# A change to a kernel

A Trainium2 kernel in raw Bass. Each change is traced through the code before it is run; then its result is given, and at the end why.

## The inputs

From the reference program:

~~~python
D_MODEL = 2048
BATCH = 1
SEQ = 256
DEPTH = 1
DEC_BATCH = 8
DEC_SEQ = 4
PAST_LEN = 2048
PAGE_SIZE = 128
D_A = D_MODEL
H_A = 8
DH_A = D_A // H_A
D_B = D_MODEL
G_B = 8
CHUNK = 128
CONV_W = 4
EPS = 1e-6
COLUMN_SPLITS = (("q", D_A), ("k", D_A), ("v", D_A), ("o", D_A), ("za", D_A),
                 ("ig", H_A), ("fg", H_A),
                 ("u", D_B), ("vb", D_B), ("zb", D_B),
                 ("ga", D_MODEL), ("gb", D_MODEL))
kernel_name = "hybrid_mlstm_gmlp_gated_decode_step"
_drawn_inputs = setup_inputs
def setup_inputs(seed: int = 0) -> dict:
    key = jax.random.key(seed)
    ks = jax.random.split(key, 24)
    f32 = jnp.float32
    nrm = lambda k, s, sc: (jax.random.normal(k, s, f32) * sc)
    n_cols = _n_cols()
    return {
        "x_prompt": nrm(ks[0], (BATCH, SEQ, D_MODEL), 1.0),
        "x_sample": nrm(ks[1], (DEC_BATCH, DEC_SEQ, D_MODEL), 1.0),
        "state_mlstm_C": nrm(ks[2], (DEC_BATCH, H_A, DH_A, DH_A), DH_A ** -0.5),
        "state_mlstm_n": nrm(ks[3], (DEC_BATCH, H_A, DH_A), DH_A ** -0.5),
        "state_mlstm_m": nrm(ks[4], (DEC_BATCH, H_A), 1.0),
        "state_conv_qk": nrm(ks[5], (DEC_BATCH, CONV_W - 1, 2 * D_A), 1.0),
        "g_pre": 1.0 + nrm(ks[6], (D_MODEL,), 0.05),
        "w_in": nrm(ks[7], (D_MODEL, n_cols), D_MODEL ** -0.5),
        "b_ig": nrm(ks[8], (H_A,), 0.1),
        "b_fg": jnp.linspace(3.0, 6.0, H_A, dtype=f32) + nrm(ks[9], (H_A,), 0.1),
        "w_conv": nrm(ks[10], (CONV_W, 2 * D_A), CONV_W ** -0.5),
        "b_conv": nrm(ks[11], (2 * D_A,), 0.02),
        "g_head": 1.0 + nrm(ks[12], (H_A, DH_A), 0.05),
        "ln_g": 1.0 + nrm(ks[13], (D_B,), 0.05),
        "ln_b": nrm(ks[14], (D_B,), 0.02),
        "w_s": nrm(ks[15], (G_B, CHUNK, CHUNK), 0.5 * CHUNK ** -0.5),
        "b_s": 1.0 + nrm(ks[16], (G_B, CHUNK), 0.1),
        "w_pa": nrm(ks[17], (D_A, D_MODEL), D_A ** -0.5),
        "w_pb": nrm(ks[18], (D_B, D_MODEL), D_B ** -0.5),
        "w_out": nrm(ks[19], (D_MODEL, D_MODEL), D_MODEL ** -0.5),
        "g_post": 1.0 + nrm(ks[20], (D_MODEL,), 0.05),
    }
def setup_inputs(seed=0):
    import zlib
    import numpy as np
    out = dict(_drawn_inputs(seed))
    spreads = {}
    factors = {'g_head': 3.454, 'ln_b': 2.792}
    for name, (base, spread) in spreads.items():
        noise = np.random.default_rng([zlib.crc32(name.encode()), seed]).standard_normal(out[name].shape)
        drawn = base * np.exp(spread * noise) if base else spread * noise
        out[name] = __import__('jax').numpy.asarray(drawn.astype(out[name].dtype))
    for name, factor in factors.items():
        out[name] = (out[name] * factor).astype(out[name].dtype)
    return out
~~~

## The kernel

This version passes the check below. Parts that the changes do not touch are left out, as marked.

~~~python
import concourse.bass as bass
from concourse import mybir
F32 = mybir.dt.float32
F32R = mybir.dt.float32r
ALU = mybir.AluOpType
ACT = mybir.ActivationFunctionType
ds = bass.ds
P = 128
D = 2048
KT = D // P
HEADS, DH = 8, 256
GROUPS = 8
TP, NB, TS = 256, 8, 4
S = NB * TS
T = TP + S
PW = 256
CK = 4
# ... lines 18 to 23 left out
HALVES = (slice(0, D // 2), slice(D // 2, D))
QUARTERS = tuple(slice(c, c + D // 4) for c in range(0, D, D // 4))
# ... lines 26 to 32 left out
Q_AT = 12
OWN_ROW = 12
def q_window(b):
    at = Q_AT + S * b - (16 * (b % 2) + OWN_ROW)
# ... lines 37 to 40 left out
EPS = 1e-6
# ... lines 42 to 47 left out
V0, G0, MB0, H0, MA0, O0 = 0, 8, 24, 40, 80, 96
# ... lines 49 to 51 left out
    def __init__(self, eng, sem, before=0):
        self.eng, self.sem, self.before, self.n = eng, sem, before, 0
# ... lines 54 to 57 left out
def build(nc, x_prompt, x_sample, state_C, state_n, state_m, state_conv, g_pre, w_in, b_ig, b_fg,
# ... lines 59 to 62 left out
    class Area:
        def __init__(self, start):
            self.at = start
        def __call__(self, name, shape, dt=F32):
            n = 4
            for s in shape[1:]:
                n *= s
            t = nc.alloc_sbuf_tensor_at(name, shape, dt, offset=self.at)
            self.at += (n + 31) // 32 * 32
            assert self.at <= limit, (name, self.at, limit)
            return t
# ... lines 74 to 81 stand in the diff
    wlo = fixed("wlo", [P, CHUNKS, CK, PW], F32R)
    ident = fixed("ident", [P, P])
    keep_w = fixed("keep_w", [P, P + S])
# ... lines 85 to 90 left out
    par0 = fixed("par0", [P, P])
    par1 = fixed("par1", [P, 64])
    ghh = fixed("ghh", [P, 16])
    rstd = fixed("rstd", [P, 3])
    stat = fixed("stat", [P, 3])
    xpart = fixed("xpart", [P, 3])
    gq = fixed("gq", [P, 3, 96])
    rows_h = fixed("rows_h", [P, 2 * T + S])
    dec_bc = fixed("dec_bc", [P, HEADS * NB])
    nacc = fixed("nacc", [P, 2, NB + 1, HEADS])
# ... lines 101 to 129 stand in the diff
    blk01 = b("blk01", [S, S])
# ... lines 131 to 137 stand in the diff
    bg = g("bg", [HEADS, 2])
    m0 = g("m0", [HEADS, NB])
# ... lines 140 to 142 left out
    gi = g("gi", [HEADS, T])
    gf = g("gf", [HEADS, T])
# ... lines 145 to 153 left out
    gqs = g("gqs", [96, T])
    gqs4 = g("gqs4", [96, P])
# ... lines 156 to 161 stand in the diff
    part = a("part", [P, 2, T])
    part_d = nc.dram_tensor("part_d", (8, P, 2 * T), F32)
    after_part = a.at
# ... lines 165 to 218 left out
    ps = nc.alloc_psum_tensor("ps", [P, 8, 512], F32)
    def sem(name):
        return nc.alloc_semaphore(name)
# ... lines 222 to 236 stand in the diff
        "gw_hi", "gw_lo", "g_mm", "g_dve", "g_act_in", "g_act"))
    g_rows, g_t, g_set, ws_t, ws_set, v_var, v_rstd, m_out = (sem(n) for n in (
        "g_rows", "g_t", "g_set", "ws_t", "ws_set", "v_var", "v_rstd", "m_out"))
# ... lines 240 to 251 left out
        sem(n) for n in ("kt_t", "kt_ev", "kvs_t", "kvs_ev", "vt_t", "vt_ev", "num_mm", "den_step", "r_set",
                         "sq_set", "var_set", "rs_set", "f_set"))
    h_set, ht_t, z_set, gate_set, yf_set, ya_hi, cp_mm, cp_ev, nn_ev, cs_mm, cs_ev = (
        sem(n) for n in ("h_set", "ht_t", "z_set", "gate_set", "yf_set", "ya_hi", "cp_mm", "cp_ev",
                         "nn_ev", "cs_mm", "cs_ev"))
    n_cols, tiles_set, role_step = sem("n_cols"), sem("tiles_set"), sem("role_step")
    inter_mm = sem("inter_mm")
    ya_lo, st_lo, kv4_set = sem("ya_lo"), sem("st_lo"), sem("kv4_set")
    block_in, block_turned = [sem("block_in0"), sem("block_in1")], sem("block_turned")
# ... lines 261 to 267 stand in the diff
        "x_again", "g_post_in", "o_sq", "osq_set", "o_var", "o_rstd", "y_set", "y_out"))
    def chunked(w):
        return w.rearrange("(c k p) n -> c p k n", k=CK, p=P)
    w_in_v, w_pa_v, w_pb_v, w_out_v = (chunked(w) for w in (w_in, w_pa, w_pb, w_out))
    xp_v = x_prompt.rearrange("o (n p) d -> p (o n) d", p=P)
    xs_v = x_sample.rearrange("b t d -> (b t) d")
# ... lines 274 to 281 left out
    def x_bank(k):
        return 2 + k % 6
    def of_c(b):
# ... lines 285 to 294 stand in the diff
                b = STATE_ORDER[n]
                for g in range(4):
                    sp.dma_start(Xb[rows_of(g), b].rearrange("s j k r -> s j (k r)"),
                                   C_blocks[:, b, ds(h, 1), :, 64 * g:64 * g + 64].squeeze(1)
                                   ).then_inc(block_in[n // 4], 16)
        def load_pair(pair, w, col, first=False, blocks=None):
            for c in range(CHUNKS):
                if not first:
# ... lines 303 to 308 stand in the diff
                        sp.wait_ge(yg_lo, GROUPS)
                        sp.wait_ge(vr_out, 32 * GROUPS)
                        sp.wait_ge(tt_set, GROUPS)
                        sp.nop(nofuse=True)
                    load_blocks(h, (b + c,))
        load_pair(V0, w_in_v, COL_VB, first=True)
# ... lines 315 to 330 left out
        sp.wait_ge(chunk_done, 4 * O0)
        sp.dma_start(gpost[:], g_post.partition_broadcast(P)).then_inc(g_post_in, 16)
        with sp.Fori(2, 8) as i:
            load_pair(O0 + i, w_out_v, PW * i)
        sp.dma_start(xres[:, 0:2, :], xp_v).then_inc(x_again, 16)
        for q in range(4):
            sp.dma_start(xres[S * q:S * q + S, 2, 0:SQ], xs_v[:, SQ * q:SQ * q + SQ]).then_inc(x_again, 16)
        y_rows = (y_prompt[0, 0:P, :], y_prompt[0, P:TP, :])
        ys_v = y_sample.rearrange("b t d -> (b t) d")
        sp.wait_ge(y_smp, 1)
        for q in range(4):
            sp.dma_start(ys_v[:, SQ * q:SQ * q + SQ], otok[S * q:S * q + S, 2, 0:SQ]).then_inc(y_out, 16)
        for k, (n, t, cols) in enumerate(Y_PARTS):
            sp.wait_ge(y_set, k + 1)
            sp.dma_start(y_rows[t][:, cols], otok[0:n, t, cols]).then_inc(y_out, 16)
        sp.wait_ge(y_out, 16 * (4 + len(Y_PARTS)))
    @block.tensor
    def _(pe):
        def chunk(pair, c, slot, free, mh_, ml_, pieces=None):
            pe.wait_ge(lo_ready, 4 * pair + (c + 1))
            if c == 0 and free is not None:
                pe.wait_ge(slot_free[slot], free)
            for kk in range(CK):
                k = CK * c + kk
                if pieces is not None:
                    pieces(k)
                for j in range(2):
                    out = ps[:, 2 * slot + j, 0:T]
                    cols = slice(P * j, P * j + P)
                    nc.tensor.matmul(out, whi[:, c, kk, cols], mh_[:, k, :], start=(k == 0), stop=False)
                    nc.tensor.matmul(out, whi[:, c, kk, cols], ml_[:, k, :], start=False, stop=False)
                    last = nc.tensor.matmul(out, wlo[:, c, kk, cols], mh_[:, k, :], start=False,
                                            stop=(k == KT - 1))
            last.then_inc(chunk_done, 1)
        def turn(out_bank, src, j):
            for t in range(2):
                pe.transpose(ps[:, out_bank, PW * t + P * j:PW * t + P * j + P],
                             src[:, j, P * t:P * t + P], ident[:])
            return pe.transpose(ps[0:S, out_bank + 1, P * j:P * j + P], src[:, j, TP:T], ident[:])
        def idle_run(n):
# ... lines 371 to 398 stand in the diff
            pe.wait_ge(w_sp_in, 32)
            for q in range(GROUPS):
                last = pe.transpose(ps[:, 6 + q // 4, P * (q % 4):P * (q % 4) + P], wsn[:, q, :], ident[:])
# ... lines 402 to 417 left out
        def turn_v(s, pair, reused=True):
# ... lines 419 to 421 left out
            for j in range(2):
                for t in range(2):
                    pe.transpose(ps[:, 4 + 2 * s, PW * t + P * j:PW * t + P * j + P],
# ... lines 425 to 462 stand in the diff
                    turn_v(1, 7)
                if c == (3 if first else 2):
# ... lines 465 to 470 stand in the diff
                        cols = slice(P * j, P * j + P)
                        for t in range(2):
                            nc.tensor.matmul(ps[:, 4 + j, P * t:P * t + P], vn[:, t, cols],
# ... lines 474 to 479 left out
        g_body(0, first=True)
# ... lines 481 to 598 left out
        def turn_half(j):
# ... lines 600 to 604 left out
            pe.transpose(ps[:, bank + 1, 0:P], vf_o[:, 1, j, TP:TP + P], ident[:]).then_inc(o_turn[j], 1)
        def last_chunk():
# ... lines 607 to 621 left out
            pe.wait_ge(same_set, 2)
# ... lines 623 to 629 left out
        def o_body(i, first=False, second=False, last_=False):
# ... lines 631 to 647 left out
        o_body(0, first=True)
        o_body(1, second=True)
# ... lines 650 to 652 left out
    def _(act):
        def split_hi(pair, c, first=False):
            act.wait_ge(raw_landed[c], 16 * pair + 16)
            if not first:
                act.wait_ge(chunk_done, 4 * pair - 3 + c)
# ... lines 658 to 709 stand in the diff
                    act.wait_ge(tok_t, 2 * i + s - 1)
                nc.scalar.activation(vf[:, s, 0:2 * TP].rearrange("p (j t) -> p j t", j=2),
                                     results(s)[:, :, 0:TP], ACT.Copy)
                nc.scalar.activation(vf[:, s, 2 * TP:].rearrange("p (j t) -> p j t", j=2),
                                     results(s)[:, :, TP:T], ACT.Copy).then_inc(vf_set, 1)
                act.wait_ge(vf_set, 2 * i + s + 1)
                act.sem_inc(slot_free[s], 1)
        v_body(0, first=True)
        v_body(1, second=True)
        with act.Fori(2, 4) as i:
            v_body(i)
# ... lines 721 to 727 stand in the diff
                split_hi(G0 + 2 + 2 * i, c)
            nc.scalar.activation(zs_g[:], results(1), ACT.Silu).then_inc(slot_free[1], 1)
            act.wait_ge(yg_ready, i + 1)
            nc.scalar.activation(yh[:, ds(2 * i, 2), :], yf_g[:], ACT.Copy).then_inc(yg_hi, 1)
        g_body(0, first=True)
        with act.Fori(1, GROUPS) as i:
            g_body(i)
        with act.Fori(0, 8) as i:
# ... lines 736 to 739 left out
            nc.scalar.activation(tg[:], results(0), ACT.Tanh, scale=0.5).then_inc(slot_free[0], 1)
            for c in range(CHUNKS):
                split_hi(MB0 + 2 + 2 * i, c)
        def to_padded(j, slot, done):
            nc.scalar.activation(xp[:, j:j + 2, HIST:XPS], ps[:, 2 * slot:2 * slot + 2, 0:TP],
                                 ACT.Copy).then_inc(done, 1)
# ... lines 746 to 757 left out
        with act.Fori(0, HEADS) as h:
# ... lines 759 to 783 left out
            for c in range(CHUNKS):
                split_hi(H0 + 4 + 5 * h, c)
                if c == 1:
                    act.wait_ge(kt_t, h + 1)
                    nc.scalar.activation(ktok[:, 0, :], ps[:, 6, 0:DH], ACT.Identity,
                                         scale=gq[:, 0, ds(h + 64, 1)])
                    nc.scalar.activation(ktok[:, 1, :], ps[:, 6, DH:2 * DH], ACT.Identity,
                                         scale=gq[:, 1, ds(h + 64, 1)]).then_inc(kt_ev, 1)
                if c == 2:
                    act.wait_ge(kvs_t, h + 1)
                    nc.scalar.activation(kst[:], ps[:, 5, 0:DH], ACT.Identity, scale=gq[:, 2, ds(h + 64, 1)])
                    for par in range(2):
                        nc.scalar.activation(vm[:, par, :], ps[:, 5, DH:2 * DH], ACT.Identity,
                                             scale=v_sign[:, par:par + 1])
                    nc.scalar.activation(vtok_h[:, 2, 0:DH], ps[:, 5, DH:2 * DH], ACT.Identity,
                                         scale=v_first[:]).then_inc(kvs_ev, 1)
            act.wait_ge(nn_ev, h + 1)
            nc.scalar.activation(og[:], results(1), ACT.Tanh, scale=0.5).then_inc(slot_free[1], 1)
            for c in range(CHUNKS):
# ... lines 803 to 815 left out
                if c == 1:
                    act.wait_ge(r_set, h + 1)
                    for t, (n, bank) in enumerate(((P, 6), (P, 7), (S, 4))):
                        nc.scalar.activation(hb[0:n, t, :], ps[0:n, bank, 0:DH], ACT.Square,
                                             scale=r3[0:n, t:t + 1],
                                             accum_out=q3[0:n, t:t + 1]).then_inc(sq_set, 1)
                if c == 2:
# ... lines 823 to 826 left out
                    for j in range(2):
                        last = nc.scalar.activation(hb[rows_of(j), 2, 0:P], ps[0:S, 4, P * j:P * j + P], ACT.Identity,
                                                    scale=f3[0:S, 2:3])
# ... lines 830 to 833 left out
        with act.Fori(0, 8) as i:
# ... lines 835 to 842 left out
            nc.scalar.activation(mh[:, ds(2 * i, 2), :], sm[:], ACT.Copy, scale=0.5).then_inc(ma_hi, 1)
        def squares(s, pair):
            act.wait_ge(otok_t, pair + 1)
            for t in range(2):
                nc.scalar.activation(squared[:, t, :], ps[:, 4 + 2 * s, PW * t:PW * t + PW], ACT.Square,
                                     accum_out=osq[:, t, pair:pair + 1])
            nc.scalar.activation(squared[0:2 * S, 2, 0:P], ps[0:2 * S, 5 + 2 * s, 0:P], ACT.Square,
                                 accum_out=osq[0:2 * S, 2, pair:pair + 1]).then_inc(o_sq, 1)
        def o_body(i, first=False, second=False, last=False):
            for s in range(2):
# ... lines 853 to 859 left out
                if last and s == 1:
# ... lines 861 to 867 left out
                    for t, (rows, bank, at) in enumerate(((every, 6, 0), (every, 6, P), (smp, 7, 0))):
                        nc.scalar.activation(squared[rows, t, 0:P], ps[rows, bank, at:at + P], ACT.Square,
                                             accum_out=osq[rows, t, 7:8]).then_inc(sq_half, 1)
                    act.wait_ge(chunk_done, 4 * PAIRS)
                    nc.scalar.activation(sqf[:, 0:TP], ps[:, 3, 0:TP], ACT.Square).then_inc(sq_f, 1)
# ... lines 873 to 877 left out
                nc.scalar.activation(vf_o[:, s, 0, TP:TP + 2 * S].rearrange("p (j t) -> p j t", j=2),
                                     results(s)[:, :, TP:T], ACT.Copy).then_inc(of_set, 1)
# ... lines 880 to 882 left out
        o_body(0, first=True)
        o_body(1)
        o_body(2)
        o_body(3, last=True)
    @block.vector
    def _(dve):
        def split_lo(pair, c):
            dve.wait_ge(hi_ready, 4 * pair + c + 1)
            nc.vector.tensor_tensor(wlo[:, c], raw[:, c], whi[:, c].bitcast(F32),
                                    ALU.subtract).then_inc(lo_ready, 1)
        def bc(ap, axis, shape):
# ... lines 894 to 934 stand in the diff
                                    wg2[:, :, 32 * j:32 * j + 8].bitcast(F32),
                                    ALU.subtract).then_inc(gw_lo, 1)
        nc.vector.memset(mv[:], 1.0).then_inc(v_var, 1)
        step = Steps(dve, g_dve)
        smp = lambda t: t[:, TP:T].rearrange("p (b t) -> p b t", t=TS)
        def gates_a():
            dve.wait_ge(g_mm, 1)
            dve.wait_ge(gb_in, 64)
            nc.vector.tensor_copy(gi[:], ps[0:8, 4, 0:T])
            step(nc.vector.tensor_copy(gf[:], ps[32:40, 4, 0:T]))
# ... lines 945 to 950 stand in the diff
            dve.wait_ge(g_act, 2)
            step(nc.vector.scalar_tensor_tensor(glf[:], gf[:], 0.0, gln[:], ALU.min, ALU.subtract))
            step(nc.vector.tensor_tensor_scan(gbc[:], r01[:], glf[:], 0.0, ALU.mult, ALU.add))
# ... lines 954 to 972 left out
        def gates_c():
# ... lines 974 to 986 left out
        def gates_d():
# ... lines 988 to 994 left out
            step(last)
# ... lines 996 to 1001 stand in the diff
            nc.vector.tensor_copy(rep4[0:TS, 0:S].rearrange("p (b t) -> p b t", t=TS),
                                  bc(ident[0:TS, 0:TS], 1, [TS, NB, TS]))
# ... lines 1004 to 1007 left out
        def w_s_blocks():
# ... lines 1009 to 1013 left out
        def from_turned(s, pair, col):
# ... lines 1015 to 1020 left out
                last = nc.vector.bn_stats(vstat[:, t, ds(pair, 1), :], ps[:, b, PW * t:PW * t + PW])
# ... lines 1022 to 1039 stand in the diff
            dve.wait_ge(v_var, 1)
            for t in range(3):
# ... lines 1042 to 1048 stand in the diff
                split_lo(G0 + 1, 0)
                from_turned(1, 7, 7 * PW)
                layer_norm_stats()
            if not first:
                dve.wait_ge(sp_mm, i)
# ... lines 1054 to 1061 stand in the diff
                n = P if t < 2 else S
                ins = nc.vector.tensor_scalar(vn[0:n, t, :], vtok[0:n, t, col], nmu[0:n, t:t + 1],
# ... lines 1064 to 1068 left out
            nc.vector.tensor_tensor(vn[0:S, 2, :], vn[0:S, 2, :], lnb[0:S, col], ALU.add).then_inc(vn_ready, 1)
            for c in range(1 if first else 0, CHUNKS):
                split_lo(G0 + 1 + 2 * i, c)
            for c in range(CHUNKS):
                split_lo(G0 + 2 + 2 * i, c)
                if c == 0:
# ... lines 1075 to 1084 left out
                    nc.vector.tensor_tensor(tt_g[:], tt_g[:], uf[:], ALU.mult).then_inc(tt_set, 1)
            dve.wait_ge(slot_free[1], G_USE[1] + i + 1)
            dve.wait_ge(tt_set, i + 1)
            nc.vector.tensor_tensor(yf_g[:], tt_g[:], zs_g[:], ALU.mult).then_inc(yg_ready, 1)
            dve.wait_ge(yg_hi, i + 1)
            nc.vector.tensor_tensor(yl[:, ds(2 * i, 2), :], yf_g[:], yh[:, ds(2 * i, 2), :].bitcast(F32),
                                    ALU.subtract).then_inc(yg_lo, 1)
        g_body(0, first=True)
# ... lines 1093 to 1328 left out
        def from_turned_o(s, pair, col):
# ... lines 1330 to 1333 left out
            smp, at = slice(S * (pair // 2), S * (pair // 2) + S), PW * (pair % 2)
# ... lines 1335 to 1339 left out
        def o_body(i, first=False, last=False):
# ... lines 1341 to 1355 left out
        o_body(0, first=True)
# ... lines 1357 to 1361 left out
        o_body(3, last=True)
# ... lines 1363 to 1373 left out
        nc.vector.tensor_scalar(sqm[:, 0:2], most[:, 0:2], 1.0 / D, EPS, ALU.mult, ALU.add).then_inc(o_most, 1)
# ... lines 1375 to 1389 left out
        nc.vector.scalar_tensor_tensor(otok[:, 2, 0:SQ], otok[:, 2, 0:SQ], rstd[:, 2:3], xres[:, 2, 0:SQ],
                                       ALU.mult, ALU.add).then_inc(y_smp, 1)
# ... lines 1392 to 1395 left out
    def _(pool):
        step = Steps(pool, pool_step)
        step(nc.gpsimd.memset(ident[:], 0.0))
        nc.gpsimd.affine_select(out=ident[:], in_=ident[:], compare_op=ALU.not_equal, fill=1.0, base=0,
                                pattern=[[-1, P]], channel_multiplier=1).then_inc(consts, 1)
# ... lines 1401 to 1424 left out
        for t, v in ((r01, 0.0), (rneg, NEVER)):
# ... lines 1426 to 1433 stand in the diff
            pool.dma_start(m0[:], state_m.rearrange("b h -> h b")).then_inc(gb_in, 16)
        pool.dma_start(nrow[:], state_n.rearrange("b h d -> (b h) d")).then_inc(gb_in, 16)
# ... lines 1436 to 1442 stand in the diff
        select(blk01[:], [[1, S]], 0, -1, 0.0)
        nc.gpsimd.affine_select(out=blk01[:].rearrange("p (b t) -> p b t", t=TS),
                                in_=blk01[:].rearrange("p (b t) -> p b t", t=TS), compare_op=ALU.is_ge,
                                fill=0.0, base=0, pattern=[[-TS, NB], [0, TS]],
                                channel_multiplier=1).then_inc(consts, 1)
        pool.dma_start(wsn[:], w_s.rearrange("g t s -> t g s")).then_inc(w_sp_in, 16)
        pool.dma_start(bsb[:].rearrange("p g t -> p (g t)"), b_s.rearrange("g t -> (g t)").partition_broadcast(P)
# ... lines 1450 to 1461 stand in the diff
            pool.nop(nofuse=True)
            pool.dma_start(vrows_p[0, :, ds(DH * i, DH)], vn[:, 1, :]).then_inc(vr_out, 16)
# ... lines 1464 to 1483 left out
        def load_rows(h):
            pool.dma_start(bcs[:], rows_d[ds(h, 1)].squeeze(0).partition_broadcast(P)).then_inc(bc_in, 16)
        pool.wait_ge(row_out, 16)
        load_rows(0)
        with pool.Fori(0, 8) as i:
            pool.wait_ge(slot_free[1], MB_USE[1] + 1 + i)
            pool.nop(nofuse=True)
            pool.dma_start(part_d[ds(i, 1)].squeeze(0), part[:].rearrange("p j t -> p (j t)")).then_inc(part_out, 16)
            pool.wait_ge(part_out, 16 * i + 16)
            pool.sem_inc(part_free, 1)
        def h_body(h, more=True):
# ... lines 1495 to 1507 left out
            nc.gpsimd.tensor_tensor(rstd[:], stat[:], half[:], ALU.pow).then_inc(rs_set, 1)
# ... lines 1509 to 1563 left out
~~~

## The check

Each version is built for the chip and then run in the instruction-level simulator with its race detector on. The run must end, and the outputs must be finite and agree with the reference within bounds. A version can fail by a data race, a semaphore race, a deadlock, NaN or inf, wrong values, a read of memory that it has not written, or a refusal by the build. The simulator fills memory that was never written with NaN and refuses most reads of bytes that still belong to an earlier tile.

## Change 1, to the kernel above

~~~diff
--- before.py
+++ after.py
@@ -74,8 +74,8 @@
     def moving(at):
         return (at + 63) // 256 * 256 + 192
     fixed = Area(moving(base))
-    xh = fixed("xh", [P, KT, T], F32R)
-    xl = fixed("xl", [P, KT, T], F32R)
+    yh = fixed("yh", [P, KT, T], F32R)
+    yl = fixed("yl", [P, KT, T], F32R)
     fixed = Area((fixed.at + 127) // 128 * 128)
     raw = fixed("raw", [P, CHUNKS, CK, PW])
     whi = fixed("whi", [P, CHUNKS, CK, PW], F32R)
@@ -101,29 +101,22 @@
     nT = fixed("nT", [P, 2, NB * HEADS])
     half = fixed("half", [P, 3])
     yarea = moving(fixed.at)
-    y_ = Area(yarea)
-    yh = y_("yh", [P, KT, T], F32R)
-    yl = y_("yl", [P, KT, T], F32R)
-    phase = y_.at
-    a = Area(phase)
-    xt = a("xt", [P, 3, D])
-    hb0 = a("hb0", [P, 3, D])
-    prow = a("prow", [P, 2, P])
+    x_ = Area(yarea)
+    xh = x_("xh", [P, KT, T], F32R)
+    xl = x_("xl", [P, KT, T], F32R)
+    phase = x_.at
+    rh, rl = yh, yl
+    xt = Area(phase)("xt", [P, 3, D])
     a = Area(phase)
     vtok = a("vtok", [P, 3, D])
     lng = a("lng", [P, D])
     lnb = a("lnb", [P, D])
     wsn = a("wsn", [P, GROUPS, P])
     bsb = a("bsb", [P, GROUPS, P])
-    a = Area(max(a.at, phase + 2 * 3 * D * 4 + 1024 + 64))
+    prow = a("prow", [P, 2, P])
     wsT = a("wsT", [P, GROUPS, P])
     b = Area(a.at)
     vf = b("vf", [P, 2, 2 * T])
-    vn = b("vn", [P, 3, DH])
-    uf = b("uf", [P, 2, T])
-    zs_g = b("zs_g", [P, 2, T])
-    tt_g = b("tt_g", [P, 2, T])
-    yf_g = b("yf_g", [P, 2, T])
     rep4 = b("rep4", [P, P])
     wd = b("wd", [P, GROUPS, S])
     tri01 = b("tri01", [P, P])
@@ -131,7 +124,15 @@
     vstat = b("vstat", [P, 3, 8, 6])
     mv = b("mv", [P, 3, 2])
     nmu = b("nmu", [P, 3])
-    ypost_end = b.at
+    rx = b("rx", [P, 3])
+    rx2 = b("rx2", [P, 3])
+    r_row = b("r_row", [P, T])
+    xT = Area(b.at)("xT", [P, KT, T])
+    vn = b("vn", [P, 3, DH])
+    uf = b("uf", [P, 2, T])
+    zs_g = b("zs_g", [P, 2, T])
+    tt_g = b("tt_g", [P, 2, T])
+    yf_g = b("yf_g", [P, 2, T])
     g = Area(yarea)
     wg = g("wg", [P, KT, 16])
     wg2 = g("wg2", [P, KT, 104], F32R)
@@ -156,6 +157,9 @@
     gdx = g("gdx", [P, HEADS, NB])
     gmn = g("gmn", [HEADS, 1 + NB])
     ones8 = g("ones8", [P, P])
+    g_rows16 = g("g_rows16", [KT, P])
+    g_col = g("g_col", [P, KT])
+    r_diag = g("r_diag", [P, T])
     assert g.at <= phase
     a = Area(phase)
     Xb = a("Xb", [P, NB, 8, 2, 32])
@@ -222,15 +226,15 @@
     raw_landed = [sem(f"raw_landed{c}") for c in range(CHUNKS)]
     hi_ready, lo_ready, chunk_done = sem("hi_ready"), sem("lo_ready"), sem("chunk_done")
     slot_free = [sem("slot0_free"), sem("slot1_free")]
-    x_in, par_in, gin, w_sp_in, ln_in = ([sem(f"x_in{t}") for t in range(3)], sem("par_in"), sem("gin"),
+    x_in, par_in, gin, w_sp_in, ln_in = ([sem(f"x_in{q}") for q in range(4)], sem("par_in"), sem("gin"),
                                          sem("w_sp_in"), sem("ln_in"))
-    x_norm_a, x_in_rest, x_sum = sem("x_norm_a"), sem("x_in_rest"), sem("x_sum")
+    x_smp_in, g_pre_in, x_pad, r_step = (sem(n) for n in ("x_smp_in", "g_pre_in", "x_pad", "r_step"))
     row_out, bc_in, n_step = sem("row_out"), sem("bc_in"), sem("n_step")
     n_turn, n_rows, tt_set = sem("n_turn"), sem("n_rows"), sem("tt_set")
     gw_zero, g_in, table_in = sem("gw_zero"), sem("g_in"), sem("table_in")
     consts, const_v, par_t, par_set = sem("consts"), sem("const_v"), sem("par_t"), sem("par_set")
-    x_sq, x_var, x_rstd, x_norm, x_t, x_hi, x_lo = (sem(n) for n in (
-        "x_sq", "x_var", "x_rstd", "x_norm", "x_t", "x_hi", "x_lo"))
+    x_sq, x_var, x_rstd, x_t, x_ev, x_hi, x_lo = (sem(n) for n in (
+        "x_sq", "x_var", "x_rstd", "x_t", "x_ev", "x_hi", "x_lo"))
     vf_set, tok_t, tok_ev = sem("vf_set"), sem("tok_t"), sem("tok_ev")
     of_set, otok_t, otok_ev = sem("of_set"), sem("otok_t"), sem("otok_ev")
     gw_hi, gw_lo, g_mm, g_dve, g_act_in, g_act = (sem(n) for n in (
@@ -261,7 +265,7 @@
     part_free, part_out, part_in = sem("part_free"), sem("part_out"), sem("part_in")
     cst_out, cp_out, nn_out, cs_out = sem("cst_out"), sem("cp_out"), sem("nn_out"), [sem("cs_out0"), sem("cs_out1")]
     o_half, of_half, o_turn = sem("o_half"), sem("of_half"), [sem("o_turn0"), sem("o_turn1")]
-    y_smp, sq_blk, same_set = sem("y_smp"), sem("sq_blk"), sem("same_set")
+    y_smp, same_set = sem("y_smp"), sem("same_set")
     sq_f, sq_half, sq_sum, o_most = sem("sq_f"), sem("sq_half"), sem("sq_sum"), sem("o_most")
     smp_stats = sem("smp_stats")
     x_again, g_post_in, o_sq, osq_set, o_var, o_rstd, y_set, y_out = (sem(n) for n in (
@@ -285,10 +289,6 @@
         return Yb[:, b // 2, :, 0:DH]
     @block.sync
     def _(sp):
-        sp.dma_start(xt[:, 0, :], xp_v[:, 0, :]).then_inc(x_in[0], 16)
-        sp.dma_start(xt[0:S, 2, :], xs_v).then_inc(x_in[2], 16)
-        sp.dma_start(xt[:, 1, HALVES[0]], xp_v[:, 1, HALVES[0]]).then_inc(x_in[1], 16)
-        sp.dma_start(xt[:, 1, HALVES[1]], xp_v[:, 1, HALVES[1]]).then_inc(x_in_rest, 16)
         C_blocks = state_C.rearrange("b h (j s) k -> s b h j k", s=32)
         def load_blocks(h, bs):
             for n in bs:
@@ -303,6 +303,8 @@
                     sp.wait_ge(lo_ready, 4 * pair - 3 + c)
                     sp.nop(nofuse=True)
                 sp.dma_start(raw[:, c], w[c, :, :, ds(col, PW)]).then_inc(raw_landed[c], 16)
+                if first:
+                    sp.dma_start(xt[:, 0:2, QUARTERS[c]], xp_v[:, :, QUARTERS[c]]).then_inc(x_in[c], 16)
                 if blocks is not None:
                     h, b = blocks
                     if c == 0:
@@ -371,28 +373,37 @@
             for _ in range(n):
                 nc.tensor.matmul(ps[:, 7, 0:P], ident[:], ident[:], start=True, stop=True)
         pe.wait_ge(consts, 1)
-        idle_run(28)
-        pe.wait_ge(par_in, 64)
-        pe.transpose(ps[:, 6, 0:P], prow[:, 0, :], ident[:])
-        pe.transpose(ps[:, 6, P:P + 64], prow[0:64, 1, :], ident[0:64, 0:64]).then_inc(par_t, 1)
-        def turn_x(k0, k1):
-            for k in range(k0, k1):
-                if k % 4 == 0:
-                    pe.wait_ge(x_norm_a, k // 4 + 1)
-                    pe.wait_ge(x_norm, 2 * (k // 4) + 2)
-                if k == 4:
-                    pe.wait_ge(par_set, 1)
-                if k >= 6:
-                    pe.wait_ge(x_lo, k - 5)
-                for t in range(2):
-                    pe.transpose(ps[:, x_bank(k), P * t:P * t + P], hb0[:, t, P * k:P * k + P], ident[:])
-                pe.transpose(ps[:, x_bank(k), TP:TP + P], hb0[:, 2, P * k:P * k + P],
-                             ident[:]).then_inc(x_t, 1)
+        idle_run(6)
+        pe.wait_ge(g_pre_in, 16)
+        pe.transpose(ps[:, 7, 256:256 + KT], g_rows16[:], ident[0:KT, 0:KT]).then_inc(par_t, 1)
+        idle_run(3)
+        def turn_x(k):
+            if k % CK == 0:
+                pe.wait_ge(x_in[k // CK], 16)
+            if k == 0:
+                pe.wait_ge(x_smp_in, 16)
+                pe.wait_ge(x_pad, 1)
+            if k == CK:
+                pe.wait_ge(x_pad, 2)
+            if k == 5:
+                pe.wait_ge(par_set, 1)
+            if k >= 6:
+                pe.wait_ge(x_ev, k - 5)
+            for t in range(3):
+                last = pe.transpose(ps[:, x_bank(k), P * t:P * t + P], xt[:, t, P * k:P * k + P], ident[:])
+            last.then_inc(x_t, 1)
+        def turn_par():
+            pe.wait_ge(par_in, 64)
+            pe.transpose(ps[:, 5, 0:P], prow[:, 0, :], ident[:])
+            pe.transpose(ps[:, 5, P:P + 64], prow[0:64, 1, :], ident[0:64, 0:64]).then_inc(par_t, 1)
+        def r_rows():
+            pe.wait_ge(r_step, 3)
+            nc.tensor.matmul(ps[:, 7, 0:T], ones8[:], r_diag[:], start=True, stop=True).then_inc(par_t, 1)
         def gate_sums():
             pe.wait_ge(gw_lo, 2)
             for k in range(KT):
-                nc.tensor.matmul(ps[0:104, 4, 0:T], wg2[:, k, :], xh[:, k, :], start=(k == 0), stop=False)
-                last = nc.tensor.matmul(ps[0:104, 4, 0:T], wg2[:, k, :], xl[:, k, :], start=False,
+                nc.tensor.matmul(ps[0:104, 4, 0:T], wg2[:, k, :], rh[:, k, :], start=(k == 0), stop=False)
+                last = nc.tensor.matmul(ps[0:104, 4, 0:T], wg2[:, k, :], rl[:, k, :], start=False,
                                         stop=(k == KT - 1))
             last.then_inc(g_mm, 1)
         def turn_w_s():
@@ -425,38 +436,45 @@
                                  vf[:, s, TP * j + P * t:TP * j + P * t + P], ident[:])
             pe.transpose(ps[0:2 * S, 5 + 2 * s, 0:P], vf[:, s, 2 * TP:], ident[:]).then_inc(tok_t, 1)
         def x_piece(k):
-            if 1 <= k <= 10:
-                turn_x(k + 5, k + 6)
+            if k + CK < KT:
+                turn_x(k + CK)
             pe.wait_ge(x_lo, k + 1)
         def v_body(i, first=False, second=False):
             for s in range(2):
                 for c in range(CHUNKS):
-                    chunk(V0 + s + 2 * i, c, s, None if first else i, xh, xl,
+                    chunk(V0 + s + 2 * i, c, s, None if first else i, rh, rl,
                           x_piece if first and s == 0 else None)
                     if first and (s, c) == (0, 3):
                         gate_sums()
                     if first and (s, c) == (1, 0):
+                        turn_par()
                         turn_w_s()
                     if c == 1 and not (first and s == 0):
                         if first:
                             pe.wait_ge(g_in, 1)
+                            pe.wait_ge(par_set, 2)
                         if second and s == 0:
                             pe.wait_ge(ws_set, 3)
+                            pe.wait_ge(r_step, 4)
                         if not (first or second):
                             pe.wait_ge(g_set, 1)
                         turn_v(1 - s, 2 * i + s - 1, reused=not (first or second and s == 0))
                     if first and (s, c) == (1, 2):
                         w_s_corners()
+                    if first and (s, c) == (1, 3):
+                        r_rows()
                     if second and (s, c) == (1, 3):
                         pe.wait_ge(tok_ev, 3)
                         gates()
-        idle_run(11)
-        turn_x(0, 6)
+        for k in range(CK):
+            turn_x(k)
         v_body(0, first=True)
         v_body(1, second=True)
         with pe.Fori(2, 4) as i:
             v_body(i)
         def g_body(i, first=False):
+            if first:
+                pe.wait_ge(x_lo, 2 * KT)
             for c in range(CHUNKS):
                 chunk(G0 + 2 * i, c, 0, G_USE[0] + i, xh, xl)
                 if first and c == 0:
@@ -465,6 +483,7 @@
                     pe.wait_ge(vn_ready, i + 1)
                     if first:
                         pe.wait_ge(tok_ev, 8)
+                        pe.wait_ge(consts, 3)
                     else:
                         pe.wait_ge(sp_used, i)
                     for j in range(2):
@@ -658,52 +677,49 @@
             nc.scalar.activation(whi[:, c], raw[:, c], ACT.Copy).then_inc(hi_ready, 1)
         def results(slot):
             return ps[:, 2 * slot:2 * slot + 2, 0:T]
+        act.dma_start(g_rows16[:], g_pre.rearrange("(n p) -> n p", p=P)).then_inc(g_pre_in, 16)
+        act.dma_start(xt[0:S, 2, :], xs_v).then_inc(x_smp_in, 16)
         act.dma_start(prow[:, 0, :], w_conv.rearrange("j (n p) -> (j n) p", p=P)).then_inc(par_in, 16)
         act.dma_start(prow[0:32, 1, :], b_conv.rearrange("(n p) -> n p", p=P)).then_inc(par_in, 16)
         act.dma_start(prow[32:48, 1, :], g_pre.rearrange("(n p) -> n p", p=P)).then_inc(par_in, 16)
         act.dma_start(prow[48:64, 1, :], g_head.rearrange("h (n p) -> (h n) p", p=P)).then_inc(par_in, 16)
         act.wait_ge(const_v, 1)
-        nc.scalar.activation(hb0[:, 0, 0:1], stat[:, 0:1], ACT.Square).then_inc(table_in, 1)
+        nc.scalar.activation(xpart[:, 0:1], stat[:, 0:1], ACT.Square).then_inc(table_in, 1)
         act.wait_ge(table_in, 1)
-        for t in (0, 2):
-            n = P if t < 2 else S
-            act.wait_ge(x_in[t], 16)
-            nc.scalar.activation(hb0[0:n, t, :], xt[0:n, t, :], ACT.Square,
-                                 accum_out=stat[0:n, t:t + 1]).then_inc(x_sq, 1)
-        act.wait_ge(x_in_rest, 16)
-        nc.scalar.activation(hb0[:, 1, QUARTERS[3]], xt[:, 1, QUARTERS[3]], ACT.Square,
-                             accum_out=xpart[:, 2:3]).then_inc(x_sq, 1)
         split_hi(0, 0, first=True)
-        act.wait_ge(x_rstd, 1)
-        def normalise(q):
-            nc.scalar.activation(hb0[:, 0, QUARTERS[q]], xt[:, 0, QUARTERS[q]], ACT.Identity,
-                                 scale=rstd[:, 0:1]).then_inc(x_norm_a, 1)
-        normalise(0)
-        normalise(1)
         act.wait_ge(par_set, 1)
         for k in range(KT):
-            if k in (4, 6):
-                normalise(k // 2)
             act.wait_ge(x_t, k + 1)
-            nc.scalar.activation(xh[:, k, :], ps[:, x_bank(k), 0:T], ACT.Identity,
-                                 scale=par1[:, 32 + k:33 + k]).then_inc(x_hi, 1)
-            if k % CK == CK - 1 and k < KT - 1:
-                split_hi(0, k // CK + 1, first=True)
+            nc.scalar.activation(xT[:, k, :], ps[:, x_bank(k), 0:T], ACT.Identity,
+                                 scale=g_col[:, k:k + 1]).then_inc(x_ev, 1)
+            if k % CK == 1 and k > CK:
+                split_hi(0, k // CK, first=True)
         act.wait_ge(gin, 16)
         act.wait_ge(gw_zero, 1)
         nc.scalar.activation(wg2[:, :, 0:8], wg[:, :, 0:8], ACT.Copy).then_inc(gw_hi, 1)
         nc.scalar.activation(wg2[:, :, 32:40], wg[:, :, 8:16], ACT.Copy).then_inc(gw_hi, 1)
+        def square_x(t):
+            n = P if t < 2 else S
+            act.wait_ge(x_t, KT)
+            nc.scalar.activation(xt[0:n, t, :], xt[0:n, t, :], ACT.Square,
+                                 accum_out=stat[0:n, t:t + 1]).then_inc(x_sq, 1)
         def v_body(i, first=False, second=False):
             for s in range(2):
                 pair = V0 + s + 2 * i
                 for c in range(CHUNKS):
                     split_hi(pair + 1, c)
-                    if first and (s, c) == (1, 1):
+                    if first and s == 0 and c < 3:
+                        square_x(c)
+                    if not (first or second):
+                        k = 8 * i - 16 + 4 * s + c
+                        act.wait_ge(x_ev, KT + k + 1)
+                        nc.scalar.activation(xh[:, ds(k, 1), :], xT[:, ds(k, 1), :], ACT.Copy).then_inc(x_hi, 1)
+                    if second and (s, c) == (0, 1):
                         act.wait_ge(g_act_in, 1)
                         nc.scalar.activation(gln[:], gab[:], ACT.Exp, scale=-1.0).then_inc(g_act, 1)
                         act.wait_ge(g_act, 1)
                         nc.scalar.activation(gln[:], gln[:], ACT.Ln, bias=1.0).then_inc(g_act, 1)
-                    if second and (s, c) == (0, 2):
+                    if second and (s, c) == (0, 3):
                         act.wait_ge(g_act_in, 2)
                         nc.scalar.activation(gy[:], gx[:], ACT.Exp).then_inc(g_act, 1)
                 if not first:
@@ -721,7 +737,9 @@
         def g_body(i, first=False):
             for c in range(CHUNKS):
                 split_hi(G0 + 1 + 2 * i, c)
-            if not first:
+            if first:
+                act.wait_ge(x_lo, 2 * KT)
+            else:
                 act.wait_ge(tt_set, i)
             nc.scalar.activation(uf[:], results(0), ACT.Copy).then_inc(slot_free[0], 1)
             for c in range(CHUNKS):
@@ -894,41 +912,20 @@
             return ap.unsqueeze(axis).broadcast_to(shape)
         nc.vector.memset(stat[:], 1.0).then_inc(const_v, 1)
         dve.wait_ge(const_v, 1)
-        nc.vector.memset(hb0[S:2 * S, 2, :], 0.0)
-        nc.vector.memset(hb0[2 * S:P, 2, :], 0.0)
-        dve.wait_ge(x_in[1], 16)
-        nc.vector.scalar_tensor_tensor(hb0[:, 1, HALVES[0]], xt[:, 1, HALVES[0]], 1.0, xt[:, 1, HALVES[0]],
-                                       ALU.mult, ALU.mult, accum_out=xpart[:, 0:1]).then_inc(x_sq, 1)
-        dve.wait_ge(x_in_rest, 16)
-        nc.vector.scalar_tensor_tensor(hb0[:, 1, QUARTERS[2]], xt[:, 1, QUARTERS[2]], 1.0, xt[:, 1, QUARTERS[2]],
-                                       ALU.mult, ALU.mult, accum_out=xpart[:, 1:2]).then_inc(x_sq, 1)
-        dve.wait_ge(x_sq, 5)
-        nc.vector.scalar_tensor_tensor(stat[:, 1:2], xpart[:, 0:1], xpart[:, 1:2], xpart[:, 2:3],
-                                       ALU.add, ALU.add).then_inc(x_sum, 1)
-        dve.wait_ge(x_sum, 1)
-        nc.vector.tensor_scalar(stat[:], stat[:], 1.0 / D, EPS, ALU.mult, ALU.add).then_inc(x_var, 1)
+        nc.vector.memset(xt[S:2 * S, 2, QUARTERS[0]], 0.0)
+        nc.vector.memset(xt[2 * S:P, 2, QUARTERS[0]], 0.0).then_inc(x_pad, 1)
+        nc.vector.memset(xt[S:2 * S, 2, D // 4:], 0.0)
+        nc.vector.memset(xt[2 * S:P, 2, D // 4:], 0.0).then_inc(x_pad, 1)
         dve.wait_ge(par_t, 1)
-        nc.vector.tensor_copy(par0[:], ps[:, 6, 0:P])
-        nc.vector.tensor_copy(par1[:], ps[:, 6, P:P + 64])
-        nc.vector.tensor_scalar(ghh[:], ps[:, 6, P + 48:P + 64], 0.5, None, ALU.mult).then_inc(par_set, 1)
-        dve.wait_ge(x_rstd, 1)
-        def normalise(q):
-            for t in (1, 2):
-                n = P if t < 2 else S
-                nc.vector.tensor_scalar(hb0[0:n, t, QUARTERS[q]], xt[0:n, t, QUARTERS[q]], rstd[0:n, t:t + 1], None,
-                                        ALU.mult).then_inc(x_norm, 1)
-        normalise(0)
+        nc.vector.tensor_copy(g_col[:], ps[:, 7, 256:256 + KT]).then_inc(par_set, 1)
         split_lo(0, 0)
-        normalise(1)
-        dve.wait_ge(par_set, 1)
         for k in range(KT):
-            if k in (4, 6):
-                normalise(k // 2)
-            if k in (4, 8, 12):
+            dve.wait_ge(x_ev, k + 1)
+            nc.vector.tensor_copy(rh[:, k, :], xT[:, k, :]).then_inc(x_hi, 1)
+            dve.wait_ge(x_hi, k + 1)
+            nc.vector.tensor_tensor(rl[:, k, :], xT[:, k, :], rh[:, k, :].bitcast(F32), ALU.subtract).then_inc(x_lo, 1)
+            if k % CK == 1 and k > CK:
                 split_lo(0, k // CK)
-            dve.wait_ge(x_hi, k + 1)
-            nc.vector.scalar_tensor_tensor(xl[:, k, :], ps[:, x_bank(k), 0:T], par1[:, 32 + k:33 + k],
-                                           xh[:, k, :].bitcast(F32), ALU.mult, ALU.subtract).then_inc(x_lo, 1)
         dve.wait_ge(gw_hi, 2)
         for j in range(2):
             nc.vector.tensor_tensor(wg2[:, :, 64 + 32 * j:72 + 32 * j], wg[:, :, 8 * j:8 * j + 8],
@@ -945,6 +942,9 @@
             nc.vector.tensor_tensor(gi[:], gi[:], ps[64:72, 4, 0:T], ALU.add)
             step(nc.vector.tensor_tensor(gf[:], gf[:], ps[96:104, 4, 0:T], ALU.add))
             dve.sem_inc(g_in, 1)
+        def gates_scaled():
+            nc.vector.tensor_tensor(gi[:], gi[:], r_row[0:HEADS, :], ALU.mult)
+            step(nc.vector.tensor_tensor(gf[:], gf[:], r_row[0:HEADS, :], ALU.mult))
             step(nc.vector.tensor_scalar(gf[:], gf[:], bg[:, 1:2], None, ALU.add))
             nc.vector.scalar_tensor_tensor(gab[:], gf[:], -1.0, gf[:], ALU.mult, ALU.max).then_inc(g_act_in, 1)
         def gates_b():
@@ -996,6 +996,32 @@
             nc.vector.tensor_tensor(nacc[:, :, 0:NB, :], n_turned.rearrange("p k (b h) -> p k b h", h=HEADS),
                                     bc(dec_bc[:].rearrange("p (h b) -> p b h", b=NB), 1, [P, 2, NB, HEADS]),
                                     ALU.mult).then_inc(g_set, 1)
+        def parameters():
+            dve.wait_ge(par_t, 2)
+            nc.vector.tensor_copy(par0[:], ps[:, 5, 0:P])
+            nc.vector.tensor_copy(par1[:], ps[:, 5, P:P + 64])
+            nc.vector.tensor_scalar(ghh[:], ps[:, 5, P + 48:P + 64], 0.5, None, ALU.mult).then_inc(par_set, 1)
+        def x_variance():
+            dve.wait_ge(x_sq, 3)
+            nc.vector.tensor_scalar(stat[:], stat[:], 1.0 / D, EPS, ALU.mult, ALU.add).then_inc(x_var, 1)
+        def x_diagonals():
+            dve.wait_ge(x_rstd, 1)
+            nc.vector.tensor_tensor(rx2[:], rx[:], rx[:], ALU.mult)
+            for t in range(3):
+                n = P if t < 2 else S
+                nc.vector.tensor_scalar(r_diag[:, P * t:P * t + n], ident[:, 0:n], rx[:, t:t + 1], None,
+                                        ALU.mult).then_inc(r_step, 1)
+        def x_row():
+            dve.wait_ge(par_t, 3)
+            nc.vector.tensor_copy(r_row[:], ps[:, 7, 0:T]).then_inc(r_step, 1)
+            dve.wait_ge(r_step, 4)
+        def scaled_x(k):
+            nc.vector.tensor_tensor(xT[:, ds(k, 1), :].squeeze(1), xT[:, ds(k, 1), :].squeeze(1), r_row[:],
+                                    ALU.mult).then_inc(x_ev, 1)
+        def lower_x(k):
+            dve.wait_ge(x_hi, KT + k + 1)
+            nc.vector.tensor_tensor(xl[:, ds(k, 1), :], xT[:, ds(k, 1), :], xh[:, ds(k, 1), :].bitcast(F32),
+                                    ALU.subtract).then_inc(x_lo, 1)
         def w_s_masked():
             dve.wait_ge(ws_t, 1)
             dve.wait_ge(consts, 2)
@@ -1022,18 +1048,25 @@
             last.then_inc(tok_ev, 1)
             dve.wait_ge(tok_ev, pair + 1)
             nc.vector.bn_stats(vstat[0:S, 2, ds(pair, 1), :], vtok[0:S, 2, ds(col, PW)]).then_inc(smp_stats, 1)
-        def v_body(i, small={}):
+        def v_body(i, small={}, scale=False):
             for s in range(2):
                 for c in range(CHUNKS):
+                    k = 8 * i - 16 + 4 * s + c
+                    if scale:
+                        scaled_x(k)
                     split_lo(V0 + 1 + s + 2 * i, c)
+                    if scale:
+                        lower_x(k)
                     if c == 1 and (s, c, 0) not in small:
                         from_turned(1 - s, 2 * i + s - 1, 2 * PW * i + PW * (s - 1))
                     for f in small.get((s, c), ()):
                         f()
-        v_body(0, {(0, 1, 0): (), (0, 3): (gates_a,), (1, 0): (w_s_masked,), (1, 2): (w_s_blocks,)})
-        v_body(1, {(0, 0): (gates_b,), (0, 3): (gates_c,), (1, 3): (gates_d,)})
+        v_body(0, {(0, 1, 0): (), (0, 3): (gates_a,), (1, 0): (parameters, w_s_masked, x_variance),
+                   (1, 2): (w_s_blocks, x_diagonals)})
+        v_body(1, {(0, 0): (x_row, gates_scaled), (0, 2): (gates_b,), (1, 0): (gates_c,), (1, 3): (gates_d,)})
+        dve.wait_ge(m_out, 32)
         with dve.Fori(2, 4) as i:
-            v_body(i)
+            v_body(i, scale=True)
         def layer_norm_stats():
             dve.wait_ge(tok_ev, 8)
             dve.wait_ge(smp_stats, 8)
@@ -1042,7 +1075,10 @@
                 n = P if t < 2 else S
                 nc.vector.bn_aggr(mv[0:n, t, :], vstat[0:n, t].rearrange("p a b -> p (a b)")).then_inc(v_var, 1)
             dve.wait_ge(v_var, 4)
-            nc.vector.tensor_scalar(stat[:], mv[:, :, 1:2].squeeze(2), EPS, None, ALU.add).then_inc(v_var, 1)
+            var = mv[:, :, 1:2].squeeze(2)
+            nc.vector.tensor_tensor(var, var, rx2[:], ALU.mult).then_inc(v_var, 1)
+            dve.wait_ge(v_var, 5)
+            nc.vector.tensor_scalar(stat[:], var, EPS, None, ALU.add).then_inc(v_var, 1)
             nc.vector.tensor_scalar(nmu[:], mv[:, :, 0:1].squeeze(2), -1.0, None, ALU.mult).then_inc(v_var, 1)
         def g_body(i, first=False):
             if first:
@@ -1054,8 +1090,11 @@
                 dve.wait_ge(vr_out, 32 * i)
             else:
                 dve.wait_ge(v_rstd, 1)
-                dve.wait_ge(v_var, 6)
+                dve.wait_ge(v_var, 7)
+                nc.vector.tensor_tensor(rstd[:], rstd[:], rx[:], ALU.mult).then_inc(v_var, 1)
+                dve.wait_ge(v_var, 8)
                 dve.wait_ge(ln_in, 32)
+                dve.wait_ge(consts, 3)
             vstep = Steps(dve, vn_step, 2 * i)
             col = ds(DH * i, DH)
             for t in range(3):
@@ -1426,8 +1465,6 @@
             nc.gpsimd.memset(t[:, 0:1], v)
             nc.gpsimd.memset(t[:, TP:T].rearrange("p (b t) -> p b t", t=TS)[:, :, 0:1], v)
         pool.dma_start(wg[:], w_in.rearrange("(k p) n -> p k n", p=P)[:, :, COL_IG:COL_IG + 16]).then_inc(gin, 16)
-        pool.wait_ge(x_var, 1)
-        nc.gpsimd.tensor_tensor(rstd[:], stat[:], half[:], ALU.pow).then_inc(x_rstd, 1)
         pool.dma_start(bg[:, 0:1], b_ig.unsqueeze(1)).then_inc(gb_in, 16)
         pool.dma_start(bg[:, 1:2], b_fg.unsqueeze(1)).then_inc(gb_in, 16)
         with nc.allow_non_contiguous_dma(reason="64 values"):
@@ -1436,7 +1473,6 @@
         pool.wait_ge(x_t, KT)
         nc.gpsimd.memset(rep4[:], 0.0)
         nc.gpsimd.memset(wd[:], 0.0)
-        nc.gpsimd.memset(vn[:, 2, :], 0.0)
         nc.gpsimd.memset(tri01[:], 1.0)
         step(nc.gpsimd.memset(blk01[:], 1.0))
         select(tri01[:], [[1, P]], 0, -1, 0.0)
@@ -1450,12 +1486,16 @@
                        ).then_inc(w_sp_in, 16)
         pool.dma_start(lng[:], ln_g.partition_broadcast(P)).then_inc(ln_in, 16)
         pool.dma_start(lnb[:], ln_b.partition_broadcast(P)).then_inc(ln_in, 16)
+        pool.wait_ge(x_var, 1)
+        nc.gpsimd.tensor_tensor(rx[:], stat[:], half[:], ALU.pow).then_inc(x_rstd, 1)
         pool.wait_ge(g_rows, 1)
         pool.dma_start(rows_d[:], rows_h[0:HEADS, :]).then_inc(row_out, 16)
         with nc.allow_non_contiguous_dma(reason="72 values"):
             pool.dma_start(m_p.rearrange("o h -> h o"), gmn[:, 0:1]).then_inc(m_out, 16)
             pool.dma_start(m_s.rearrange("b h -> h b"), gmn[:, 1:]).then_inc(m_out, 16)
-        pool.wait_ge(v_var, 6)
+        pool.wait_ge(x_lo, 2 * KT)
+        nc.gpsimd.memset(vn[:, 2, :], 0.0).then_inc(consts, 1)
+        pool.wait_ge(v_var, 7)
         nc.gpsimd.tensor_tensor(rstd[:], stat[:], half[:], ALU.pow).then_inc(v_rstd, 1)
         with pool.Fori(0, GROUPS) as i:
             pool.wait_ge(vn_ready, i + 1)
~~~

### Trace

1. Hunks in order.
- Layout: `yh/yl` (alias `rh/rl`) move to the fixed area and `xh/xl` to `yarea`, over the `g` tiles. `hb0` goes, `prow` moves behind `bsb`. New: `rx, rx2, r_row, xT` (under `vn..yf_g`), `g_rows16, g_col, r_diag`.
- Semaphores: four `x_in`; new `x_smp_in, g_pre_in, x_pad, r_step, x_ev`; `sq_blk` removed.
- SP: x is loaded by quarters inside the first `load_pair`.
- PE: `g_pre` transposed into bank 7, then `idle_run(3)`. `turn_x` reads raw `xt`, `turn_par` writes bank 5, `r_rows` writes bank 7. The v pairs and gates use `rh/rl`. New waits.
- ACT: evacuates to `xT`, `square_x` in place, `xh` copies in trips 2 and 3, Exp steps moved.
- DVE: pad memsets, `g_col` copy, `rh/rl` split, `gates_scaled`, `parameters`, `x_*`, layer norm rescaled, `v_var` counts.
- Pool: `rx` pow and `vn` memset moved; `consts` reaches 3.

2. Bank 7 at the start. PE issues `pe.transpose(ps[:, 7, 256:256 + KT], g_rows16[:], ...).then_inc(par_t, 1)` and then `idle_run(3)`, three matmuls into `ps[:, 7, 0:P]` on all 128 partitions. DVE does `dve.wait_ge(par_t, 1)` and `tensor_copy(g_col[:], ps[:, 7, 256:256 + KT])`, also on all 128 partitions. Does anything order the copy against the three matmuls? `par_t` fires on the transpose, which comes before them. They increment nothing. PE's first wait on `par_set`, which the copy raises, is `if k == 5: pe.wait_ge(par_set, 1)`, after them. DVE waits on nothing else before the copy. The Trainium skill, "PSUM — Partial Sum Buffer", states that a TensorE write and a VectorE read in one bank and quadrant collide even on disjoint columns. The earlier version kept these apart: parameters in bank 6, idle matmuls in bank 7. The pair is unordered on every schedule, so this is a bank conflict.

3. Other banks. `x_bank(k) = 2 + k % 6`.
- k=5 uses bank 7 and overwrites columns 256:384 only after `par_set` 1.
- k=6 (bank 2) waits `x_ev` 1, and k=15 (bank 5) waits `x_ev` 10, which covers k=9.
- `x_piece(15)` waits `x_lo` 16, so all x banks are drained before `gate_sums` (bank 4), slot 1 (banks 2 and 3), `turn_par` (bank 5) and `turn_w_s` (banks 6 and 7).
- `turn_v(0, 0)` into banks 4 and 5 waits `g_in` 1 and `par_set` 2.
- `r_rows` waits `r_step` 3, which DVE raises after `w_s_masked` and `w_s_blocks`.
- `turn_v(1, 1)` into banks 6 and 7 waits `r_step` 4, the `r_row` copy.
These close.

4. First pair, progress. ACT and DVE split chunks 1, 2, 3 after k=5, 9, 13. PE issues `turn_x(5)` in piece 1 (chunk 0), `turn_x(9)` in piece 5 (chunk 1) and `turn_x(13)` in piece 9 (chunk 2). Each comes one chunk before `lo_ready` 2, 3, 4 is needed. `x_in[k // 4]` matches columns `P*k`. No cycle forms here.

5. Scale chain. ACT squares at (0,0..2), giving `x_sq` 3. DVE `x_variance` at (1,0) raises `x_var`, Pool's pow raises `x_rstd`, and DVE `x_diagonals` at (1,2) brings `r_step` to 3. PE `r_rows` follows chunk (1,3), giving `par_t` 3. DVE `x_row` comes after `split_lo(3,0)`, which needs `chunk_done` 9, that is PE chunk (2,0), issued after `r_rows`. ACT waits `g_act_in` 1 at second (0,1) and 2 at (0,3); DVE supplies them at (0,0) and (0,2). Pool's printed lines before `x_var` wait only on `x_t`. The chain is acyclic.

6. `xt` under `vtok`, both 24576 bytes at `phase`. `square_x` overwrites `xt` after `act.wait_ge(x_t, KT)`. The first `vtok` write is `from_turned(0, 0)` at (1,1), behind `dve.wait_ge(x_sq, 3)` at (1,0). The pad rows 32:128 are zeroed in two parts and waited by `x_pad` 1 at k=0 and 2 at k=4. Ordered.

7. Trips 2 and 3. k = 8i − 16 + 4s + c runs 0..7, then 8..15. `x_ev` holds 16 from ACT, and `scaled_x(k)` makes it 17+k, which equals ACT's `KT + k + 1`. `x_hi` holds 16 from DVE, and ACT makes it 17+k, matching `lower_x`. `x_lo` ends at 32. The later incrementer depends on the earlier, so each value has one source. `xh` overwrites the `g` tiles only after `gates_d` and `dve.wait_ge(m_out, 32)`.

8. `xT` under `vn, uf, zs_g, tt_g, yf_g`. ACT waits `x_lo` 32 before `uf`. Pool waits `x_lo` 32 before the `vn` memset. DVE and PE wait `consts` 3; the printed increments are `ident`, `blk01` and this memset. `yh` is rewritten in `g_body`, after the v pairs that read it as `rh`.

9. First writers. `r_diag` is written on columns 0:128, 128:256, 256:288 for all partitions. `stat[32:, 2]` keeps the memset 1.0 until `x_variance` scales it, so `rx` is finite there, and it multiplies zeros of `ident`. The writer of `ones8` is left out. Later users of `yarea` (lines 165 to 218) and any use of `sq_blk` are left out too.

10. Values. Gates are raw sums times `r_row`, with the bias added after. Layer norm: variance·rx² + EPS, then `rstd·rx` applied to raw v minus raw mean, which equals normalising the scaled v. `v_var` counts: memset 1, aggregates 4, product 5, `stat` 6, `nmu` 7, `rstd·rx` 8. The waits 5, 7, 7, 8 agree.

11. Space past `phase`: 24576 + 16384 + 8192 + 1024 + 4096 = 54272. Then `vf` 4608, `rep4` 512, `wd` 1024, `tri01` 512, `blk01` 128, `vstat` 576, four small tiles 128, `r_row` 1152, together 8640. With `xT` 18432 the sum is 81344, against 74048 before. Printed tiles below `phase`: 73728 + 49152 + 7040 = 129920. The total is 211264 plus about 320 of alignment, against about 212992 usable by the Trainium skill, "SBUF — State Buffer". About 1.4 KB remains for lines 85 to 90. Those lines, `base` and `limit` are left out, so the sum cannot be closed. The `g` area grows by 1728 bytes.

12. Weighing. A space refusal would come first, but it rests on unseen lines and is only possible. Waits, counts and arithmetic close. The certain fault in the printed lines is step 2: the `g_col` copy out of bank 7 has no order against `idle_run(3)` writing bank 7, and it is met in the first instructions. It would escape only if conflicts were judged by address, since the columns are disjoint. The forecast is a PSUM bank conflict reported as a data race.

Verdict before the run: it fails with a data race (chance of passing: 30 in 100).

### Result

The version failed with a data race.

~~~text
PsumBankConflict: PSUM bank conflict (core 0): DVE READ(ps) and the earlier PE WRITE(ps) both use PSUM bank 7, partitions 0-31, and nothing orders them: the earlier instruction is PE instruction #10 and engine DVE is only synchronized with PE instructions through #7.
Prior Instruction I-958 :  PE Matmult out=[dt.float32@ps_set+3584:[[4096, 128], [1, 128]]] in=[dt.float32@ident_54_set:[[128, 128], [1, 128]], dt.float32@ident_54_set:[[128, 128], [1, 128]]] start_tensor_calc=True stop_tensor_calc=True tile_size=(128, 128) tile_position=(0, 0) 
Current Instruction I-5266 : DVE TensorCopy wait:S[par_t]>=1 out=[dt.float32@g_col_125_set:[[16, 128], [1, 16]]] in=[dt.float32@ps_set+3840:[[4096, 128], [1, 16]]]  update:S[par_set]++1
~~~

## Trying a fix

Step 2 found it. PE instruction #10 is the last `idle_run(3)` matmul, DVE knows PE only through #7, the `g_pre` transpose behind `par_t` 1, and the READ is the `g_col` copy from bank 7. Bank 6, free until `turn_x(4)`, separates them; its `par_set` wait must move to k=4.

~~~diff
--- before.py
+++ after.py
@@ -376,5 +376,5 @@
         idle_run(6)
         pe.wait_ge(g_pre_in, 16)
-        pe.transpose(ps[:, 7, 256:256 + KT], g_rows16[:], ident[0:KT, 0:KT]).then_inc(par_t, 1)
+        pe.transpose(ps[:, 6, 256:256 + KT], g_rows16[:], ident[0:KT, 0:KT]).then_inc(par_t, 1)
         idle_run(3)
         def turn_x(k):
@@ -386,5 +386,5 @@
             if k == CK:
                 pe.wait_ge(x_pad, 2)
-            if k == 5:
+            if k == 4:
                 pe.wait_ge(par_set, 1)
             if k >= 6:
@@ -918,5 +918,5 @@
         nc.vector.memset(xt[2 * S:P, 2, D // 4:], 0.0).then_inc(x_pad, 1)
         dve.wait_ge(par_t, 1)
-        nc.vector.tensor_copy(g_col[:], ps[:, 7, 256:256 + KT]).then_inc(par_set, 1)
+        nc.vector.tensor_copy(g_col[:], ps[:, 6, 256:256 + KT]).then_inc(par_set, 1)
         split_lo(0, 0)
         for k in range(KT):
~~~

The idle matmuls stay in bank 7 while the copy reads bank 6, whose next writer, `turn_x(4)`, now waits for `par_set` 1. DVE raises that count after the transpose and the pad memsets, neither of which needs k=4, so no cycle arises. Counts and space are unchanged. The stop came in the first instructions, so a later fault, likely around the left-out lines, may still be hidden. Chance of passing: 66 in 100.

The patched version passed the check.

The pass confirms that the bank and the moved wait together close the conflict; it was not run on a chip. The patch cures the fault. "must move to k=4" is too strong: the `par_set` wait could stand anywhere between the `g_pre` transpose and `turn_x(4)`, and it could even stay at k=5, since the first `chunk` waits `lo_ready` 1 before `turn_x(4)` and DVE raises that in `split_lo(0, 0)`, after the copy. Issuing `idle_run(3)` before that transpose would also do, in bank 7.

## Why change 1 failed

The rule is in the Trainium skill, "PSUM — Partial Sum Buffer": two engines must be ordered per bank and quadrant, not per address. By that page a chip raises a collision error when the accesses overlap, and the reader can get wrong data, here `g_col`. Before the change, the DVE copies behind `par_t` read bank 6, away from the idle matmuls in bank 7.

The trace in hindsight. The forecast was right, by the real cause. Step 2 decided it: it named the `g_col` copy, the three idle matmuls after the `par_t` increment, and the late `par_set` wait. Its sentence that DVE waits on nothing else before the copy is not exact: `dve.wait_ge(const_v, 1)` also stands before it. That wait is for DVE's own memset of `stat`, so it gives no order against PE and the finding stands.

The result settles two doubts of step 12: conflicts are judged by bank, and the build did not refuse for space, since the version ran. Steps 9 and 11 rested on left-out lines (`ones8`, `sq_blk`, later users of `yarea`, `base`, `limit`). The patched version changes none of these, so they held no fault the check finds. The trace named no second fault, and the run showed none.

To carry over. When a small PE result is placed in spare columns of a PSUM bank, list every access by an engine other than the reader to that bank in the quadrants that are read, above all the PE writes issued after the instruction that carries the increment, warm-up matmuls included. Each needs an order against the read, or the result needs another bank or other quadrants, where the next access by another engine must then wait for the read.
